# A change to a kernel

A Trainium2 kernel in raw Bass. Each change is traced through the code before it is run; then its result is given, and at the end why.

## The inputs

From the reference program:

~~~python
D_MODEL = 1024
BATCH = 1
SEQ = 1024
DEPTH = 1
CHUNK = 64
S5_WIDTH = 512
S5_GROUP = 16
S5_GROUPS = S5_WIDTH // S5_GROUP
S5_STATE = 64
CONV_WIDTH = 512
CONV_K = 3
ATTN_HEADS = 8
HEAD_DIM = 64
ATTN_WIDTH = ATTN_HEADS * HEAD_DIM
Q_BLOCK = 128
N_BRANCH = 3
MIX_WIDTH = S5_WIDTH + CONV_WIDTH + ATTN_WIDTH
D_FF = 4 * D_MODEL
IN_WIDTH = S5_WIDTH + 3 * CONV_WIDTH + 3 * ATTN_WIDTH + ATTN_HEADS + N_BRANCH * D_MODEL
EPS = 1e-6
NEG_INF = -1e30
ATTN_HEADS_PER_GROUP = 8
DILATED_GROUPS = ((128, 1), (512, 4), (2048, 16))
N_DIL = len(DILATED_GROUPS)
ATTN_WIDTH_2 = ATTN_HEADS_PER_GROUP * HEAD_DIM
ROPE_DIM = HEAD_DIM // 4
ROPE_THETA = 500000.0
BLK = 128
SGU_CHUNK = 128
SGU_GROUPS = 8
SGU_WIDTH = D_MODEL // 2
SGU_GROUP_DIM = SGU_WIDTH // SGU_GROUPS
D_FF_2 = -(-8 * D_MODEL // (3 * 256)) * 256
QKV_COLS = 3 * N_DIL * ATTN_WIDTH_2
IN_COLS = QKV_COLS + 2 * SGU_WIDTH + 2 * D_MODEL
_drawn_inputs = setup_inputs
def setup_inputs(seed=0):
    out = dict(first_inputs(seed))
    for name, value in second_inputs(seed + 1).items():
        if name != "x":
            out[name + "_2"] = value
    return out
def setup_inputs(seed=0):
    import zlib
    import numpy as np
    out = dict(_drawn_inputs(seed))
    spreads = {}
    factors = {'b_gate': 8.0,
     's5_a_re': 64.0,
     's5_a_im': 112.008,
     's5_log_dt': 111.328,
     's5_b_re': 200.0,
     's5_b_im': 200.0,
     's5_c_re': 200.0,
     's5_c_im': 200.0,
     'norm1_g_2': 8.0,
     'sgu_ln_g_2': 61.824,
     'sgu_ln_b_2': 57.939,
     'b_spatial_2': 2.683,
     'norm2_g_2': 25.042,
     'final_g_2': 23.98}
    for name, (base, spread) in spreads.items():
        noise = np.random.default_rng([zlib.crc32(name.encode()), seed]).standard_normal(out[name].shape)
        drawn = base * np.exp(spread * noise) if base else spread * noise
        out[name] = __import__('jax').numpy.asarray(drawn.astype(out[name].dtype))
    for name, factor in factors.items():
        out[name] = (out[name] * factor).astype(out[name].dtype)
    return out
~~~

## The kernel

This version passes the check below. Parts that the changes do not touch are left out, as marked.

~~~python
from contextlib import ExitStack
import concourse.bass as bass
from concourse import mybir
F32 = mybir.dt.float32
F32R = mybir.dt.float32r
I32 = mybir.dt.int32
ALU = mybir.AluOpType
ACT = mybir.ActivationFunctionType
AX = mybir.AxisListType.X
P = 128
L = 1024
D = 1024
KT = D // P
# ... lines 14 to 16 left out
S5W, GRP, NG, ST = 512, 16, 32, 64
# ... lines 18 to 20 left out
O_U, O_X, O_B, O_C = 0, 512, 1024, 1536
# ... lines 22 to 25 left out
SC, NC = 8, 128
GB = 8
# ... lines 28 to 47 left out
        self.sem, self.n = sem, 0
# ... lines 49 to 52 left out
def hybrid_kernel(nc, A, out, upto=99):
    ctx = ExitStack()
    with ctx:
# ... lines 56 to 59 left out
        ps = ctx.enter_context(nc.psum_tensor("ps", [P, 8, HALF], F32))
        scratch = {n: nc.dram_tensor(n, s, F32).ap() for n, s in (
# ... lines 62 to 110 left out
        (y_hi, y_lo, yt, gate, bcur) = phase([
            ("y_hi", [P, 4, L], F32R), ("y_lo", [P, 4, L], F32R),
            ("yt", [P, 2, L], F32), ("gate", [P, 4, HALF], F32), ("bcur", [P, 2], F32)])
        (xr, sq, ht) = phase([
            ("xr", [P, KT, L], F32), ("sq", [P, 3, L], F32), ("ht", [P, 2, L], F32)])
        (f_hi, f_lo, fr, fv) = phase([
            ("f_hi", [P, 2, 2, L], F32R), ("f_lo", [P, 2, 2, L], F32R),
            ("fr", [P, 4, HALF], F32), ("fv", [P, 2, HALF], F32)])
        at_big.close()
        (COSR, SINR, Q2, K2, V2, rt, rp, PB2, PT2, OS, mx2) = phase([
            ("COSR", [P, L], F32), ("SINR", [P, L], F32), ("Q2", [64, 4, L], F32), ("K2", [64, 4, L], F32),
# ... lines 122 to 127 left out
        (Yd, dl, cw, ct, gu, gv, wsp, wspT, lng, lnb, bsp, st6, mv, st_tmp) = phase([
            ("Yd", [P, 4, L], F32), ("dl", [P, 2, 3, HEADS, HD + 2], F32), ("cw", [P, 4, 3 * HEADS], F32),
            ("ct", [P, 3, AW], F32), ("gu", [P, 4, L], F32), ("gv", [P, 8, 512], F32), ("wsp", [P, 8, P], F32),
# ... lines 131 to 134 left out
        pe_a, pe_b = sig("pe_tile_a"), sig("pe_tile_b")
        dve_a, dve_b, act_a, act_b = sig("dve_took_a"), sig("dve_took_b"), sig("act_took_a"), sig("act_took_b")
        dv, ac, po, pe_s = sig("dve_step"), sig("act_step"), sig("pool_step"), sig("pe_step")
        d_in, d_in2, d_tab = sig("loaded"), sig("loaded_more"), sig("tables_loaded")
        d_out, d_out_pool = sig("stored"), sig("stored_by_gpsimd")
        d_const, d_vec = sig("constants_loaded"), sig("vectors_loaded")
        def unit_no(c, i=None, per=2):
            return c, i, per
# ... lines 143 to 145 left out
        def load_unit(sp, u, src, shape):
            c, i, per = u
            if c >= 2:
                sp.wait_ge(s_lo.sem, upto_unit(u, -1))
            k, n = shape
            sp.dma_start(raw[c % 2][:, 0:k * n].rearrange("p (k n) -> p k n", k=k), src).then_inc(ld[c % 2].sem, 16)
        def split_hi(act, u, early=False):
            c, i, per = u
            if i is None and (c >= N_UNITS or (c in early_units and not early)):
                return
            half = 16 * (c // 2 + 1)
            act.wait_ge(ld[c % 2].sem, half if i is None else 8 * per * i + half)
            if c >= 2:
                act.wait_ge(s_begun.sem, upto_unit(u, 0))
            nc.scalar.activation(whi[c % 2][:, :], raw[c % 2][:, :], ACT.Copy).then_inc(s_hi.sem, 1)
# ... lines 161 to 167 left out
        def mm3(out_, lhs, rhs, ks, begins=False):
            for k in range(ks):
                for n, (a, b) in enumerate(((0, 0), (0, 1), (1, 0))):
# ... lines 171 to 179 left out
        def feature_tiles(pe, u, ks, src, bank, waits, ready, after=lambda n: None):
# ... lines 181 to 189 left out
        def first_tiles(pe, u, src, waits, ready, kwait):
# ... lines 191 to 195 left out
            for k in range(KT):
                kwait(k)
                for n in range(4):
                    m, half = n // 2, n % 2
                    for q, (a, b) in enumerate(((0, 0), (0, 1), (1, 0))):
# ... lines 201 to 207 left out
        compute_signals = [pe_a, pe_b, dve_a, dve_b, act_a, act_b, dv, ac, po, pe_s, d_in, d_in2, d_tab]
        marks = [{}, {}]
        class Stage:
            def __init__(self):
                self.after = [(x, n) for x, n in marks[-1].items() if n and marks[-2].get(x, 0) != n]
            def close(self, stores=True):
                marks.append({x: x.n for x in compute_signals + ([d_out, d_out_pool] if stores else [])})
            def begin(self, e, stores=True):
                for x, n in self.after:
                    if stores or x not in (d_out, d_out_pool):
# ... lines 218 to 228 left out
        class LoadX(Stage):
# ... lines 230 to 233 left out
            def act(self, e):
                for t in range(8):
                    if t >= 2:
                        e.wait_ge(pe_a.sem, self.a + 2 * (t - 1))
                    e.dma_start(sq[:, t % 2, :], A["x"][0, t * P:(t + 1) * P, :]).then_inc((d_in, d_in2)[t % 2].sem, 16)
# ... lines 239 to 308 left out
        class Norm(Stage):
            def __init__(self, row, post=None, x=None, x_in=None, final=None, bank=4, keep=False):
# ... lines 311 to 318 left out
                if keep:
                    d_out.take(16)
            def ready(self, k):
                return [(dv, self.d + after_b(k))]
            def act(self, e):
# ... lines 324 to 330 left out
                if self.keep:
                    e.dma_start(scratch["x_keep"], big[:, :, :]).then_inc(d_out.sem, 16)
                for k in range(KT):
                    e.wait_ge(dv.sem, self.d + after_a(k))
                    nc.scalar.activation(h_hi[:, k, :], ht[:, k % 2, :], ACT.Copy).then_inc(ac.sem, 1)
                    if k == 4:
                        split_hi(e, unit_no(self.next_unit + 1), early=True)
# ... lines 338 to 367 left out
        class Store0(Stage):
            def __init__(self):
                super().__init__()
                d_out.take(16)
            def act(self, e):
                self.begin(e)
                e.dma_start(scratch["x_keep"], big[:, :, :]).then_inc(d_out.sem, 16)
        class Final(Stage):
            def __init__(self, final):
# ... lines 377 to 379 left out
                d_out.take(16 * 8)
            def act(self, e):
                self.r.act(e, self.final)
                for t in range(8):
                    e.wait_ge(dve_a.sem, self.da + 2 * t + 2)
                    e.dma_start(out[0, t * P:(t + 1) * P, :], xr[:, t, :]).then_inc(d_out.sem, 16)
# ... lines 386 to 405 left out
        class Out(Stage):
# ... lines 407 to 413 left out
            def sp(self, e):
                for j in range(4):
                    load_unit(e, unit_no(self.u + j), w_cols(self.w, 0, 256 * j, KT, 256), (KT, 256))
            def act(self, e):
                e.wait_ge(pe_a.sem, self.a)
                for k in range(KT):
                    e.wait_ge(dv.sem, self.merge.final(k))
                    nc.scalar.activation(h_hi[:, k, :], big[:, k, :], ACT.Copy).then_inc(ac.sem, 1)
                e.wait_ge(pe_b.sem, self.merge.b + 16 * self.merge.nb)
                e.dma_start(xr[:, :, :], scratch["x_keep"]).then_inc(d_in.sem, 16)
                with e.Fori(0, 2) as i:
                    for j in range(2):
                        split_hi(e, unit_no(self.u + 1 + j, i))
# ... lines 427 to 430 left out
            def dve(self, e):
# ... lines 432 to 438 left out
                with e.Fori(0, 2) as i:
                    for n in range(8):
                        e.wait_ge(pe_a.sem, 8 * i + (self.a + n + 1))
                        at = (slice(None), bass.ds(4 * i + n // 2, 1), slice((n % 2) * HALF, (n % 2 + 1) * HALF))
                        if self.add_x:
                            nc.vector.tensor_tensor(big[at], ps[:, n % 4, :].unsqueeze(1), xr[at], ALU.add
                                                    ).then_inc(dve_a.sem, 1)
                        else:
                            nc.vector.tensor_copy(big[at], ps[:, n % 4, :].unsqueeze(1)).then_inc(dve_a.sem, 1)
# ... lines 448 to 453 left out
        def w_cols(w, row0, col0, ks, n):
            return w[row0:row0 + ks * P, col0:col0 + n].rearrange("(k p) n -> p k n", p=P)
        class Merge(Stage):
            def __init__(self, w_in, gate_col, w_branch, bias):
                super().__init__()
                self.w_in, self.gate_col, self.wb, self.bias = w_in, gate_col, w_branch, bias
# ... lines 460 to 462 left out
                self.aa = act_a.take(16 * nb)
# ... lines 464 to 473 left out
            def sp(self, e):
                for b in range(self.nb):
                    for i in range(4):
                        u = self.u + 8 * b + 2 * i
                        load_unit(e, unit_no(u), w_cols(self.w_in, 0, self.gate_col[b] + 256 * i, KT, 256), (KT, 256))
                        load_unit(e, unit_no(u + 1), w_cols(self.wb[b], 0, 256 * i, 4, 256), (4, 256))
            def act(self, e):
                self.begin(e)
                for b in range(self.nb):
                    for k in range(4):
# ... lines 484 to 486 left out
                        e.dma_start(yt[:, k % 2, :], scratch["y_keep"][b, :, k, :]).then_inc((d_in, d_in2)[k % 2].sem, 16)
                        if k == 0:
                            continue
                        if k == 1 and b:
                            e.wait_ge(pe_b.sem, self.b + 16 * b)
                        for kk in (0, 1) if k == 1 else (k,):
                            e.wait_ge((d_in, d_in2)[kk % 2].sem, self.i[kk % 2] + 16 * ((4 * b + kk) // 2 + 1))
                            nc.scalar.activation(y_hi[:, kk, :], yt[:, kk % 2, :], ACT.Copy).then_inc(ac.sem, 1)
                    with e.Fori(0, 4) as i:
                        if self.bias is not None:
                            e.wait_ge(act_a.sem, 4 * i + (self.aa + 16 * b))
                            nc.scalar.activation(bcur[:, :], vecs[:, bass.ds(2 * i + (self.bias + 8 * b), 2)],
                                                 ACT.Copy).then_inc(ac.sem, 1)
                        split_hi(e, unit_no(self.u + 8 * b + 1, i))
                        for n in range(4):
# ... lines 502 to 505 left out
                            if self.bias is None:
                                nc.scalar.activation(gate[:, n, :], ps[:, n, :], ACT.Sigmoid).then_inc(act_a.sem, 1)
                            else:
                                nc.scalar.activation(
                                    gate[:, n, :], ps[:, n, :], ACT.Sigmoid,
                                    bias=bcur[:, n // 2:n // 2 + 1]).then_inc(act_a.sem, 1)
                        split_hi(e, unit_no(self.u + 8 * b + 2, i))
# ... lines 513 to 517 left out
            def dve(self, e):
                self.begin(e)
                for b in range(self.nb):
# ... lines 521 to 524 left out
                    with e.Fori(0, 4) as i:
                        for n in range(4):
                            dst = big[:, bass.ds(2 * i + n // 2, 1), (n % 2) * HALF:(n % 2 + 1) * HALF]
                            e.wait_ge(act_a.sem, 4 * i + (self.aa + 16 * b + n + 1))
                            e.wait_ge(pe_b.sem, 4 * i + (self.b + 16 * b + n + 1))
                            if b == 0:
                                nc.vector.tensor_tensor(dst, gate[:, n, :].unsqueeze(1), ps[:, 4 + n, :].unsqueeze(1),
                                                        ALU.mult).then_inc(dv.sem, 1)
                            else:
# ... lines 534 to 536 left out
                                nc.vector.tensor_tensor(dst, dst, gate[:, n, :].unsqueeze(1), ALU.add).then_inc(dv.sem, 1)
            def pe(self, e):
                self.begin(e, stores=False)
                for b in range(self.nb):
                    with e.Fori(0, 4) as i:
                        feature_tiles(e, unit_no(self.u + 8 * b, i), KT, H, 0,
                                      lambda n: [(act_a, 4 * i + (self.aa + 16 * b + n - 3))], pe_a)
# ... lines 544 to 546 left out
        class FeedForward(Stage):
            def __init__(self, ups, down, width, norm, onto_x, load_x=False):
                super().__init__()
                self.norm, self.onto_x, self.stored = norm, onto_x, d_out.n
# ... lines 551 to 556 left out
                self.aa, self.db, self.d = act_a.take(4 * n), dve_b.take(16 * n), dv.take(8 * n)
# ... lines 558 to 583 left out
            def sp(self, e):
                def col(c, i):
                    return 256 * c if i is None else e.snap(512 * i + 256 * c)
                def ups(c, i, us):
                    for w, u in zip(self.ups, us):
                        load_unit(e, u, w[:, bass.ds(col(c, i), 256)].rearrange("(k p) n -> p k n", p=P), (KT, 256))
                def down(c, i, u):
                    load_unit(e, u, self.down[bass.ds(col(c, i), 256), :].rearrange("(k p) n -> p k n", p=P), (2, D))
                self.slots(e, ups, down)
                if self.x_in is not None:
                    e.wait_ge(d_out.sem, self.stored)
                    e.wait_ge(pe_a.sem, self.a + 4 * self.g * self.n)
                    e.dma_start(xh[:, :, :], scratch["x_keep"]).then_inc(d_in.sem, 16)
            def act(self, e):
                self.begin(e)
                def ups(c, i, us):
                    split_hi(e, (us[0][0] + 1,) + us[0][1:])
                    for n in range(4):
# ... lines 602 to 604 left out
                        nc.scalar.activation(fr[:, n, :], ps[:, n, :], ACT.Relu if self.g == 1 else ACT.Silu
                                             ).then_inc(act_a.sem, 1)
                    if self.g == 2:
                        split_hi(e, (us[1][0] + 1,) + us[1][1:])
                def down(c, i, u):
                    split_hi(e, (u[0] + 1,) + u[1:])
                self.slots(e, ups, down)
            def pool(self, e):
                split_lo(e, unit_no(self.u + 1))
                self.begin(e)
                if not self.onto_x:
                    e.wait_ge(d_out.sem, self.stored)
# ... lines 617 to 631 left out
            def dve(self, e):
                self.begin(e)
                def ups(c, i, us):
                    for n in range(4):
                        e.wait_ge(act_a.sem, self.at(self.aa, 4, c, i) + (n + 1))
# ... lines 637 to 655 left out
            def pe(self, e):
                def ups(c, i, us):
# ... lines 658 to 661 left out
                    elif self.g == 1:
                        feature_tiles(e, us[0], KT, H, 0, lambda n: [(act_a, self.at(self.aa, 4, c, i) + (n - 3))], pe_a)
# ... lines 664 to 666 left out
                    if self.g == 2:
                        feature_tiles(e, us[1], KT, H, 0,
                                      lambda n: [(act_a, self.at(self.aa, 4, c, i) + (n + 1))], pe_a)
                def down(c, i, u):
                    w = unit_view(u[0], 2)
                    e.wait_ge(s_lo.sem, upto_unit(u, 1))
                    e.wait_ge(po.sem, self.at(self.o, 4, c, i) + 5)
                    for t in range(16):
                        m, half = t // 2, t % 2
                        e.wait_ge(dve_b.sem, self.at(self.db, 16, c, i) + (t - 3))
                        mm3(ps[:, 4 + t % 4, :], lambda a, k: w(a, k, m * P, P),
                            lambda b, k: (f_hi, f_lo)[b][:, c % 2, k, half * HALF:(half + 1) * HALF],
                            2, t == 0).then_inc(pe_b.sem, 1)
                self.slots(e, ups, down)
# ... lines 681 to 687 stand in the diff
        class S5(Stage):
            def __init__(self):
                super().__init__()
                self.u = take_units(2)
                self.a, self.aa = pe_a.take(16), act_a.take(16)
                self.out = d_out.take(64)
            def close(self):
                super().close()
                marks[-1][s5_done] = 4
# ... lines 697 to 702 stand in the diff
                    for half in range(2):
                        e.dma_start(nat[0:NG, 2 + k, half * ST:(half + 1) * ST], A[name][0]).then_inc(m["s5_ld"], 16)
                e.dma_start(sm[:, 19, :], A["s5_log_dt"][0:1, :].partition_broadcast(P)).then_inc(m["s5_ld"], 16)
                e.dma_start(DD[:, :], A["s5_d"][0].rearrange("g h -> h g"),
                            allow_slow_non_contiguous=True).then_inc(m["s5_ld"], 16)
                for n, (o, i, fn, sc) in enumerate(((1, 0, ACT.Tanh, 0.5), (5, 4, ACT.Tanh, 0.5),
                                                    (7, 6, ACT.Sin, 1.0), (8, 6, ACT.Sin, 0.5))):
                    if n != 3:
# ... lines 711 to 727 stand in the diff
                    for k, (lo, hi_) in enumerate(((cre, cim), (cim, cre))):
                        e.dma_start(nat[:, k, 0:ST], lo[rows, :]).then_inc(m["s5_in"], 16)
                        e.dma_start(nat[:, k, ST:P], hi_[rows, :]).then_inc(m["s5_in"], 16)
                    gr = slice(f * GB, f * GB + GB)
                    bre = A["s5_b_re"][0][gr].rearrange("g p h -> p g h")
                    bim = A["s5_b_im"][0][gr].rearrange("g p h -> p g h")
# ... lines 734 to 744 stand in the diff
                    nc.scalar.activation(W2[:, :, 0:ST], v[:, :, ST:P], ACT.Copy)
                    nc.scalar.activation(W2[:, :, ST:P], v[:, :, 0:ST], ACT.Copy, scale=-1.0).then_inc(m["s5_w"], 1)
# ... lines 747 to 752 stand in the diff
                        last = nc.scalar.activation(
                            yv[:, 4 * b:4 * b + 4], ps[:, 4 + b, :].rearrange("p (g t h) -> p g t h", g=4, t=SC),
                            ACT.Gelu_apprx_tanh)
                    last.then_inc(m["s5_g"], 1)
                    e.wait_ge(m["s5_yT"], f + 1)
                    if f:
                        e.wait_ge(d_out.sem, self.out + 16 * f)
                    for b in range(2):
                        last = nc.scalar.activation(
                            YA[:, :].rearrange("p (c t) -> p t c", t=SC)[:, 4 * b:4 * b + 4, :],
# ... lines 763 to 782 stand in the diff
                def link(ins):
                    ins.then_inc(m["s5_step"], 1)
                    n[0] += 1
                    e.wait_ge(m["s5_step"], n[0])
                def tt(o, a, b, op):
                    link(nc.vector.tensor_tensor(o, a, b, op))
                def ts(o, a, s1, op0, s2=None, op1=ALU.bypass):
                    link(nc.vector.tensor_scalar(o, a, s1, s2, op0, op1))
                S = [sm[:, j, :] for j in range(20)]
                e.wait_ge(m["s5_ld"], 16 * 6)
                ts(S[9], S[19], 1.4426950408889634, ALU.mult)
# ... lines 794 to 800 left out
                link(nc.vector.tensor_copy(ki[:, :], S[9]))
                def expm1(o, th):
                    ts(S[10], th, -1.0, ALU.mult, 1.0, ALU.add)
                    link(nc.vector.reciprocal(S[10], S[10]))
# ... lines 805 to 812 left out
                link(nc.vector.tensor_copy(S[11], ps[:, 6, NG:2 * NG]))
# ... lines 814 to 835 left out
                link(nc.vector.reciprocal(S[14], S[14]))
# ... lines 837 to 844 left out
                link(nc.vector.memset(PR[:, :, 0:1], 1.0))
                link(nc.vector.memset(PI[:, :, 0:1], 0.0))
                link(nc.vector.tensor_scalar(PR[:, :, 1:2], S[9].unsqueeze(2), 1.0, None, ALU.add))
                link(nc.vector.tensor_copy(PI[:, :, 1:2], S[10].unsqueeze(2)))
                scr = tm[:, 0:NG * 4].rearrange("p (g k) -> p g k", g=NG)
                def cmul(o_r, o_i, x_r, x_i, y_r, y_i, s):
                    tt(o_r, x_r, y_r, ALU.mult)
                    tt(s, x_i, y_i, ALU.mult)
                    tt(o_r, o_r, s, ALU.subtract)
                    tt(o_i, x_r, y_i, ALU.mult)
                    tt(s, x_i, y_r, ALU.mult)
                    tt(o_i, o_i, s, ALU.add)
                for k in (1, 2, 4):
                    bc = lambda x: x[:, :, k:k + 1].to_broadcast([P, NG, k])
                    cmul(PR[:, :, k + 1:2 * k + 1], PI[:, :, k + 1:2 * k + 1], PR[:, :, 1:k + 1], PI[:, :, 1:k + 1],
                         bc(PR), bc(PI), scr[:, :, 0:k])
                for k in range(3):
                    tt(S[13], S[13], S[13], ALU.mult)
                link(nc.vector.tensor_copy(MR[:, 0, :], S[8]))
                link(nc.vector.tensor_copy(MI[:, 0, :], S[7]))
                for k in range(3):
                    tt(S[17], MR[:, 0, :], MI[:, 0, :], ALU.mult)
                    tt(MR[:, 0, :], MR[:, 0, :], MR[:, 0, :], ALU.mult)
                    tt(MI[:, 0, :], MI[:, 0, :], MI[:, 0, :], ALU.mult)
                    tt(MR[:, 0, :], MR[:, 0, :], MI[:, 0, :], ALU.subtract)
# ... lines 870 to 878 stand in the diff
                    ts(b2, b2, c_sgn, ALU.mult)
                    s1 = tm[:, 0:GB * GRP].rearrange("p (g h) -> p g h", g=GB)
                    tt(BA[:, :, :], b1, q_r, ALU.mult)
                    tt(s1, b2, q_i, ALU.mult)
                    tt(BA[:, :, :], BA[:, :, :], s1, ALU.add)
                    tt(BB[:, :, :], b2, q_r, ALU.mult)
                    tt(s1, b1, q_i, ALU.mult)
                    tt(BB[:, :, :], BB[:, :, :], s1, ALU.subtract)
                    def power_sum(o, lo, cnt, x, y, op, done):
                        pr = PR[:, gr, lo:lo + cnt].unsqueeze(3).to_broadcast([P, GB, cnt, GRP])
                        pi = PI[:, gr, lo:lo + cnt].unsqueeze(3).to_broadcast([P, GB, cnt, GRP])
                        s = tm[:, 0:GB * cnt * GRP].rearrange("p (g k h) -> p g k h", g=GB, k=cnt)
                        tt(o, pr, x.unsqueeze(2).to_broadcast([P, GB, cnt, GRP]), ALU.mult)
# ... lines 892 to 897 stand in the diff
                    cT = lambda k: ps[:, 6, k * P:(k + 1) * P].rearrange("p (g h) -> p g h", h=GRP)
                    ts(C1[:, :, :], cT(0), c_nsgn, ALU.mult)
# ... lines 900 to 908 stand in the diff
                                               ps[0:GRP, 2:4, :].rearrange("p b (g n) -> p (b g) n", n=P)))
                    dg = tm[0:GRP, 0:GB * GRP].rearrange("p (g h) -> p g h", g=GB)
                    tt(dg, ident[0:GRP, 0:GRP].unsqueeze(1).to_broadcast([GRP, GB, GRP]),
# ... lines 912 to 924 stand in the diff
                    tt(zz[:, :, :], CT[:, :, :], v(0), ALU.mult)
                    tt(s, SN[:, :, :], v(2), ALU.mult)
                    tt(zz[:, :, :], zz[:, :, :], s, ALU.add)
                    for g in range(GB):
                        link(nc.vector.tensor_tensor_scan(
                            zz[:, g, :], sm[:, 13, f * GB + g:f * GB + g + 1].to_broadcast([P, NC]), zz[:, g, :],
                            0.0, ALU.mult, ALU.add))
                    e.wait_ge(m["s5_tz"], 128 * (f + 1))
# ... lines 933 to 941 stand in the diff
                nc.tensor.transpose(ps[:, 6, 0:NG], nat[0:NG, 2, :], ident[0:NG, 0:NG])
                nc.tensor.transpose(ps[:, 6, NG:2 * NG], nat[0:NG, 3, :], ident[0:NG, 0:NG]).then_inc(m["s5_natT"], 1)
                for j in range(2):
                    u = unit_no(self.u + j)
                    w = unit_view(u[0], KT)
                    e.wait_ge(s_lo.sem, upto_unit(u, 1))
                    for s in range(SC):
                        n = 8 * j + s
                        if n >= 4:
                            e.wait_ge(act_a.sem, self.aa + n - 3)
                        mm3(ps[:, n % 4, 0:256], lambda a, k: H[a][:, k, s::SC], lambda b, k: w(b, k, 0, 256), KT,
                            s == 0).then_inc(pe_a.sem, 1)
# ... lines 954 to 960 stand in the diff
                        last = nc.tensor.transpose(ps[:, 6, k * P:(k + 1) * P], nat[:, k, :], ident)
                    last.then_inc(m["s5_cT"], 1)
                    e.wait_ge(m["s5_wt"], f + 1)
                    if f:
                        e.wait_ge(m["s5_sg"], f)
                    for g in range(GB):
                        last = nc.tensor.transpose(ps[:, g // 4, (g % 4) * P:(g % 4 + 1) * P], WT[:, g, :], ident)
                    last.then_inc(m["s5_wT"], 1)
                    if f:
                        e.wait_ge(m["s5_g"], f)
                    for g in range(GB):
                        last = nc.tensor.transpose(
                            ps[:, 4 + g // 4, (g % 4) * P:(g % 4 + 1) * P],
                            U[:, f * GB + g, :, :].rearrange("p s h -> p (s h)"), ident)
                    last.then_inc(m["s5_uT"], 1)
                    e.wait_ge(m["s5_mm"], f + 1)
                    for g in range(GB):
                        last = nc.tensor.matmul(
                            ps[0:GRP, 2 + g // 4, (g % 4) * P:(g % 4 + 1) * P], BA[:, g, :],
                            MM[:, g, 0:SC, :].rearrange("p k h -> p (k h)"), start=True, stop=True)
# ... lines 981 to 983 left out
                    e.wait_ge(m["s5_kp"], f + 1)
                    for k, W in enumerate((W1, W2)):
                        for g in range(GB):
# ... lines 987 to 991 left out
                    e.wait_ge(m["s5_tz"], 128 * (f + 1))
                    for g in range(GB):
                        o = ps[:, 4 + g // 4, (g % 4) * P:(g % 4 + 1) * P]
                        nc.tensor.matmul(o, ug[:, g, :], TZ[:, g, :], start=True, stop=False)
                        nc.tensor.matmul(o, PP[:, 0, g, 0:NC], MM[:, g, 1:, :].rearrange("p k h -> p (k h)"),
                                         start=False, stop=False)
                        last = nc.tensor.matmul(o, PP[:, 1, g, 0:NC], M2[:, g, :, :].rearrange("p k h -> p (k h)"),
                                                start=False, stop=True)
                    last.then_inc(m["s5_y"], 1)
                    e.wait_ge(m["s5_g"], f + 1)
                    for t in range(SC):
                        last = nc.tensor.transpose(
                            ps[:, 6 + t // 4, (t % 4) * P:(t % 4 + 1) * P],
# ... lines 1005 to 1010 stand in the diff
                    last.then_inc(m["s5_glu"], 1)
        class Conv(Stage):
            def __init__(self):
                super().__init__()
                self.u = take_units(6)
                self.a, self.aa = pe_a.take(24), act_a.take(8)
                self.d = dv.take(1 + 2 * 14)
                self.out = d_out.take(16)
            def sp(self, e):
                for j in range(2):
                    for k, o in enumerate((O_X, O_C, O_B)):
                        load_unit(e, unit_no(self.u + 3 * j + k), w_cols(A["w_in"][0], 0, o + 256 * j, KT, 256), (KT, 256))
            def act(self, e):
                self.begin(e)
                for j in range(2):
                    split_hi(e, unit_no(self.u + 3 * j + 1))
                    for n in range(4):
                        if j:
                            e.wait_ge(dv.sem, self.d + 1 + 14 * (j - 1) + 7 * (n // 2) + 2)
                        e.wait_ge(pe_a.sem, self.a + 12 * j + n + 1)
                        nc.scalar.activation(cx[:, n // 2, (n % 2) * HALF:(n % 2 + 1) * HALF], ps[:, n, :],
                                             ACT.Copy).then_inc(act_a.sem, 1)
                    split_hi(e, unit_no(self.u + 3 * j + 2))
                    split_hi(e, unit_no(self.u + 3 * j + 3))
                e.wait_ge(dv.sem, self.d + 29)
                e.dma_start(scratch["y_keep"][1], cacc[:, :, :]).then_inc(d_out.sem, 16)
# ... lines 1037 to 1039 left out
            def dve(self, e):
                self.begin(e)
                nc.vector.memset(vbuf[:, 0:2], 0.0).then_inc(dv.sem, 1)
                for j in range(2):
                    for q in range(2):
                        f = 2 * j + q
                        d = self.d + 1 + 7 * f
                        for half in range(2):
                            e.wait_ge(act_a.sem, self.aa + 4 * j + 2 * q + half + 1)
# ... lines 1049 to 1054 left out
                        nc.vector.tensor_scalar(cacc[:, f, :], vbuf[:, 0:L], tap(0), None, ALU.mult).then_inc(dv.sem, 1)
                        for t in (1, 2):
                            e.wait_ge(dv.sem, d + 2 + t)
                            nc.vector.scalar_tensor_tensor(out=cacc[:, f, :], in0=vbuf[:, t:t + L], scalar=tap(t),
                                                           in1=cacc[:, f, :], op0=ALU.mult, op1=ALU.add).then_inc(dv.sem, 1)
                        e.wait_ge(dv.sem, d + 5)
                        for half in range(2):
                            sl = slice(half * HALF, (half + 1) * HALF)
# ... lines 1063 to 1065 left out
            def pe(self, e):
                self.begin(e)
                for j in range(2):
# ... lines 1069 to 1071 left out
                    feature_tiles(e, unit_no(self.u + 3 * j + 2), KT, H, 0,
                                  lambda n: [(act_a, self.aa + 4 * j + n + 1)], pe_a)
        class Decay(Stage):
# ... lines 1075 to 1078 left out
            def sp(self, e):
                load_unit(e, unit_no(self.u), w_cols(A["w_in"][0], 0, O_F, KT, 256), (KT, 256))
            def act(self, e):
                self.begin(e)
                split_hi(e, unit_no(self.u + 1))
# ... lines 1084 to 1092 left out
            def dve(self, e):
# ... lines 1094 to 1103 left out
                nc.vector.tensor_tensor_scan(cum[0:HEADS, :], ones[0:HEADS, 0:1].to_broadcast([HEADS, L]), z, 0.0,
# ... lines 1105 to 1117 left out
        class Attention(Stage):
            def __init__(self, hg):
# ... lines 1120 to 1126 left out
                if hg:
                    self.out = d_out.take(16)
            def sp(self, e):
                for k, o in enumerate((O_Q, O_K, O_V)):
                    load_unit(e, unit_no(self.u + k), w_cols(A["w_in"][0], 0, o + 256 * self.hg, KT, 256), (KT, 256))
            def act(self, e):
                self.begin(e)
                hs = slice(4 * self.hg, 4 * self.hg + 4)
                e.dma_start(QA[64:65, :, :], cum[hs, :]).then_inc(d_in.sem, 16)
                e.dma_start(KA[65:66, :, :], cum[32 + hs.start:32 + hs.stop, :]).then_inc(d_in.sem, 16)
                for k in range(3):
                    split_hi(e, unit_no(self.u + k + 1))
# ... lines 1139 to 1146 left out
                if self.hg:
                    e.wait_ge(dve_a.sem, self.da + 52)
                    e.dma_start(scratch["y_keep"][2], Yc[:, :, :]).then_inc(d_out.sem, 16)
# ... lines 1150 to 1152 left out
            def dve(self, e):
                self.begin(e)
                for k, X in enumerate((QA, KA)):
                    for n in range(4):
                        j, half = n // 2, n % 2
                        sl = slice(half * HALF, (half + 1) * HALF)
# ... lines 1159 to 1249 left out
        class Rope(Stage):
# ... lines 1251 to 1253 left out
            def act(self, e):
                self.begin(e)
                e.dma_start(posi, A["positions_2"].partition_broadcast(P)).then_inc(d_in.sem, 16)
# ... lines 1257 to 1281 left out
        class Dilated(Stage):
# ... lines 1283 to 1292 left out
            def sp(self, e):
                for k in range(3):
                    c = O2_QKV + 1536 * k + 512 * self.g + 256 * self.hg
                    load_unit(e, unit_no(self.u + k), w_cols(A["w_in_2"][0], 0, c, KT, 256), (KT, 256))
            def act(self, e):
                self.begin(e, stores=False)
                for k in range(3):
                    split_hi(e, unit_no(self.u + k + 1))
# ... lines 1301 to 1313 left out
            def pool(self, e):
                for k in range(3):
                    split_lo(e, unit_no(self.u + k + 1))
                dst = scratch["dil_keep"][self.g][:, 4 * self.hg:4 * self.hg + 4, :]
# ... lines 1318 to 1321 left out
            def dve(self, e):
                self.begin(e, stores=False)
                dil = self.dil
                for k, X in enumerate((Q2, K2)):
                    for n in range(4):
                        j, half = n // 2, n % 2
                        sl = slice(half * HALF, (half + 1) * HALF)
# ... lines 1329 to 1339 left out
                        for hh in range(2):
                            o = X[:, 2 * j + hh, :].rearrange("p (r l) -> p l r", r=dil)[:, half * HALF // dil:(half + 1) * HALF // dil, :]
                            pr = slice(HD * hh, HD * hh + HD)
# ... lines 1343 to 1360 left out
                for b in range(8):
# ... lines 1362 to 1371 left out
                    nc.vector.tensor_scalar(OS[:, b, :, HD + 1:HD + 2], mx2[:, 4 * b:4 * b + 4].unsqueeze(2), -1.0, None,
# ... lines 1373 to 1434 left out
        class CombineAndGate(Stage):
            def __init__(self):
# ... lines 1437 to 1450 left out
                self.aa, self.da = act_a.take(24), dve_a.take(8)
                d_out.take(32)
            def sp(self, e):
                for k, o in enumerate((O2_V, O2_U)):
                    for j in range(2):
                        load_unit(e, unit_no(self.u + 2 * k + j), w_cols(A["w_in_2"][0], 0, o + 256 * j, KT, 256),
                                  (KT, 256))
            def act(self, e):
                self.begin(e)
                def load_tile(t):
                    e.dma_start(dl[:, t % 2], scratch["dil_keep"][:, t * P:(t + 1) * P, :, :].rearrange(
                        "g p h n -> p g h n")).then_inc((d_in, d_in2)[t % 2].sem, 16)
                load_tile(0)
                e.dma_start(wsp[:, :, :], A["w_spatial_2"][0].rearrange("g t s -> t g s")).then_inc(d_tab.sem, 16)
                e.dma_start(lng[:, :], A["sgu_ln_g_2"].partition_broadcast(P)).then_inc(d_tab.sem, 16)
                e.dma_start(lnb[:, :], A["sgu_ln_b_2"].partition_broadcast(P)).then_inc(d_tab.sem, 16)
                for g in range(8):
                    e.dma_start(bsp[64 * (g % 2):64 * (g % 2) + 64, g // 2, :],
                                A["b_spatial_2"][0, g:g + 1, :].partition_broadcast(64)).then_inc(d_tab.sem, 16)
# ... lines 1470 to 1474 left out
                def v_tile(n):
                    j, t = n // 8, n % 8
                    e.wait_ge(pe_a.sem, self.a + n + 1)
                    nc.scalar.activation(gv[:, t, 256 * j:256 * j + 256], ps[:, t % 4, 0:256], ACT.Gelu
                                         ).then_inc(act_a.sem, 1)
                def u_tile(n):
                    j, r = n // 4, n % 4
                    e.wait_ge(pe_a.sem, self.a + 16 + n + 1)
                    nc.scalar.activation(gu[:, 2 * j + r // 2, (r % 2) * HALF:(r % 2 + 1) * HALF], ps[:, r, :],
                                         ACT.Gelu).then_inc(act_a.sem, 1)
# ... lines 1485 to 1488 left out
                for q in range(8):
                    if q % 2 == 0:
                        split_hi(e, unit_no(self.u + q // 2 + 1))
# ... lines 1492 to 1498 left out
                e.dma_start(scratch["y_keep"][0], Yd[:, :, :]).then_inc(d_out.sem, 16)
                e.wait_ge(dv.sem, self.d + self.gate_at + 16)
                e.dma_start(scratch["y_keep"][1], gu[:, :, :]).then_inc(d_out.sem, 16)
# ... lines 1502 to 1504 left out
            def dve(self, e):
# ... lines 1506 to 1515 left out
                def combine(t):
# ... lines 1517 to 1532 left out
                    step(nc.vector.tensor_tensor(by_g(W_), by_g(W_), cw[:, 3, 0:8].unsqueeze(1).to_broadcast([P, 3, 8]),
                                                 ALU.mult))
                    o, s = [ct[:, j, :].rearrange("p (h n) -> p h n", h=8) for j in (t % 2, 2)]
                    wg = lambda g: cw[:, 1, 8 * g:8 * g + 8].unsqueeze(2).to_broadcast([P, 8, HD])
# ... lines 1537 to 1540 left out
                def norm_two(q):
                    for t in (2 * q, 2 * q + 1):
                        e.wait_ge(act_a.sem, self.aa + 8 + t + 1)
                        step(nc.vector.bn_stats(st6[:, :], gv[:, t, :]))
                        step(nc.vector.bn_aggr(mv[:, t, 0:2], st6[:, :]))
                    two = slice(2 * q, 2 * q + 2)
# ... lines 1547 to 1550 left out
                    for k, (t, op) in enumerate((t, op) for op in range(3) for t in (2 * q, 2 * q + 1)):
# ... lines 1552 to 1556 left out
                        else:
                            ins = nc.vector.tensor_tensor(v, v, (lng, lnb)[op - 1][:, :], (ALU.mult, ALU.add)[op - 1])
                        ins.then_inc(dv.sem, 1)
                    n[0] += 6
                for x in self.order:
                    assert n[0] == self.at[x], (x, n[0])
                    if x == "mask":
                        e.wait_ge(d_tab.sem, self.tab + 16 * 11)
                        step(nc.vector.tensor_tensor(wsp[:, :, :], wsp[:, :, :], tril.unsqueeze(1).to_broadcast([P, 8, P]),
# ... lines 1566 to 1582 left out
            def pe(self, e):
# ... lines 1584 to 1592 left out
                for j in range(2):
# ... lines 1594 to 1596 left out
                    for t in range(8):
                        n = 8 * j + t
                        if n >= 4:
                            e.wait_ge(act_a.sem, self.aa + n - 3)
# ... lines 1601 to 1615 left out
                e.wait_ge(act_a.sem, self.aa + 24)
# ... lines 1617 to 1663 left out
        def _(sp):
            sp.dma_start(cst[:, :], A["constants"]).then_inc(d_const.sem, 16)
# ... lines 1666 to 1669 left out
            sp.dma_start(ht[V_BG:V_BG + 24, 0, 0:P], A["b_gate"][0].rearrange("(k p) -> k p", p=P)).then_inc(d_vec.sem, 16)
            sp.dma_start(ht[V_CW:V_CW + 12, 0, 0:P], A["conv_w"][0].rearrange("t (k p) -> (t k) p", p=P)).then_inc(d_vec.sem, 16)
            sp.dma_start(bf[0:HEADS, :], A["fox_b_f"][0].rearrange("(h a) -> h a", a=1)).then_inc(d_vec.sem, 16)
            for s in stages:
                s.sp(sp)
            sp.wait_ge(d_out.sem, d_out.n)
# ... lines 1676 to 1731 left out
~~~

## The check

Each version is built for the chip and then run in the instruction-level simulator with its race detector on. The run must end, and the outputs must be finite and agree with the reference within bounds. A version can fail by a data race, a semaphore race, a deadlock, NaN or inf, wrong values, a read of memory that it has not written, or a refusal by the build. The simulator fills memory that was never written with NaN and refuses most reads of bytes that still belong to an earlier tile.

## Change 1, to the kernel above

~~~diff
--- before.py
+++ after.py
@@ -681,7 +681,7 @@
         m = {n: sig(n) for n in (
             "s5_in", "s5_natT", "s5_arg", "s5_fun", "s5_cT", "s5_wt", "s5_mm", "s5_m2", "s5_wT", "s5_k", "s5_w",
             "s5_kp", "s5_tz", "s5_uT", "s5_ug", "s5_v", "s5_p", "s5_y", "s5_g", "s5_yT", "s5_ya", "s5_glu",
-            "s5_sg", "s5_out", "s5_step", "s5_wg", "s5_ld")}
+            "s5_sg", "s5_out", "s5_step", "s5_wg", "s5_ld", "s5_win")}
         s5_done = m["s5_out"]
         s5_done.take(4)
         m = {n: x.sem for n, x in m.items()}
@@ -697,6 +697,11 @@
             def sp(self, e):
                 for j in range(2):
                     load_unit(e, unit_no(self.u + j), w_cols(A["w_in"][0], 0, O_U + 256 * j, KT, 256), (KT, 256))
+                kp = PP[0:GRP].rearrange("p a g n -> p (a g n)")[:, 0:GB * 240].rearrange("p (g n) -> p g n", g=GB)
+                for f in range(4):
+                    e.wait_ge(m["s5_kp"], f + 1)
+                    for s in range(SC):
+                        e.dma_start(TZ[s * GRP:(s + 1) * GRP, :, :], kp[:, :, s * GRP:s * GRP + P]).then_inc(m["s5_tz"], 16)
             def act(self, e):
                 self.begin(e)
                 for k, name in enumerate(("s5_a_re", "s5_a_im")):
@@ -711,17 +716,7 @@
                         e.wait_ge(m["s5_arg"], n + 1)
                     nc.scalar.activation(sm[:, o, :], sm[:, i, :], fn, scale=sc).then_inc(m["s5_fun"], 1)
                 split_hi(e, unit_no(self.u + 1))
-                for n in range(16):
-                    j, s = n // 8, n % 8
-                    e.wait_ge(pe_a.sem, self.a + n + 1)
-                    nc.scalar.activation(U[:, 16 * j:16 * j + 16, SC - 1 - s, :],
-                                         ps[:, n % 4, 0:256].rearrange("p (g h) -> p g h", h=GRP),
-                                         ACT.Copy).then_inc(act_a.sem, 1)
-                    if n == 7:
-                        split_hi(e, unit_no(self.u + 2))
-                for f in range(4):
-                    if f:
-                        e.wait_ge(m["s5_out"], f)
+                def load_groups(f):
                     rows = slice(f * P, f * P + P)
                     cre = A["s5_c_re"][0].rearrange("g h p -> (g h) p")
                     cim = A["s5_c_im"][0].rearrange("g h p -> (g h) p")
@@ -734,11 +729,25 @@
                     for k, (lo, hi_) in enumerate(((bre, bim), (bim, bre))):
                         e.dma_start(bst[0:ST, k], lo).then_inc(m["s5_in"], 16)
                         e.dma_start(bst[ST:P, k], hi_).then_inc(m["s5_in"], 16)
-                    if f == 0:
-                        e.wait_ge(m["s5_wg"], 1)
+                load_groups(0)
+                for n in range(16):
+                    j, s = n // 8, n % 8
+                    e.wait_ge(pe_a.sem, self.a + n + 1)
+                    nc.scalar.activation(U[:, 16 * j:16 * j + 16, SC - 1 - s, :],
+                                         ps[:, n % 4, 0:256].rearrange("p (g h) -> p g h", h=GRP),
+                                         ACT.Copy).then_inc(act_a.sem, 1)
+                    if n == 7:
+                        split_hi(e, unit_no(self.u + 2))
+                def load_glu(f):
                     for g in range(GB):
                         e.dma_start(WG[g * GRP:(g + 1) * GRP, g * GRP:(g + 1) * GRP],
-                                    A["s5_w_glu"][0, f * GB + g]).then_inc(m["s5_in"], 16)
+                                    A["s5_w_glu"][0, f * GB + g]).then_inc(m["s5_win"], 16)
+                def store(f):
+                    e.wait_ge(m["s5_out"], f + 1)
+                    e.dma_start(scratch["y_keep"][0, :, f, :], YA[:, :]).then_inc(d_out.sem, 16)
+                e.wait_ge(m["s5_wg"], 1)
+                load_glu(0)
+                for f in range(4):
                     e.wait_ge(m["s5_wT"], f + 1)
                     v = ps[:, 0:2, :].rearrange("p b (g n) -> p (b g) n", n=P)
                     nc.scalar.activation(W1[:, :, :], v, ACT.Copy)
@@ -747,6 +756,10 @@
                     e.wait_ge(m["s5_uT"], f + 1)
                     nc.scalar.activation(ug[:, :, :], ps[:, 4:6, :].rearrange("p b (g n) -> p (b g) n", n=P),
                                          ACT.Copy).then_inc(m["s5_ug"], 1)
+                    if f < 3:
+                        load_groups(f + 1)
+                    if f:
+                        store(f - 1)
                     e.wait_ge(m["s5_y"], f + 1)
                     yv = WT[:, :, :].rearrange("p a b -> p (a b)").rearrange("p (t g h) -> p g t h", t=SC, g=GB)
                     for b in range(2):
@@ -763,20 +776,16 @@
                             ps[:, 6 + b, :].rearrange("p (t c) -> p t c", t=4), ACT.Copy)
                     last.then_inc(m["s5_ya"], 1)
                     e.wait_ge(m["s5_glu"], f + 1)
-                    nc.scalar.activation(tm[:, 0:L], ps[:, 0:2, :].rearrange("p b n -> p (b n)"),
+                    nc.scalar.activation(zz[:, :, :].rearrange("p g n -> p (g n)"), ps[:, 0:2, :].rearrange("p b n -> p (b n)"),
                                          ACT.Sigmoid).then_inc(m["s5_sg"], 1)
-                    e.wait_ge(m["s5_out"], f + 1)
-                    e.dma_start(scratch["y_keep"][0, :, f, :], YA[:, :]).then_inc(d_out.sem, 16)
+                    if f < 3:
+                        load_glu(f + 1)
+                store(3)
             def pool(self, e):
                 self.begin(e)
                 nc.gpsimd.memset(WG[:, :], 0.0).then_inc(m["s5_wg"], 1)
                 split_lo(e, unit_no(self.u + 1))
                 split_lo(e, unit_no(self.u + 2))
-                kp = PP[0:GRP].rearrange("p a g n -> p (a g n)")[:, 0:GB * 240].rearrange("p (g n) -> p g n", g=GB)
-                for f in range(4):
-                    e.wait_ge(m["s5_kp"], f + 1)
-                    for s in range(SC):
-                        e.dma_start(TZ[s * GRP:(s + 1) * GRP, :, :], kp[:, :, s * GRP:s * GRP + P]).then_inc(m["s5_tz"], 16)
             def dve(self, e):
                 self.begin(e)
                 n = [0]
@@ -870,9 +879,24 @@
                     ts(MI[:, 0, :], S[17], 2.0, ALU.mult)
                 for j in range(6):
                     cmul(MR[:, j + 1, :], MI[:, j + 1, :], MR[:, j, :], MI[:, j, :], MR[:, j, :], MI[:, j, :], S[17])
+                def turn_tables(f):
+                    gr = slice(f * GB, f * GB + GB)
+                    link(nc.vector.memset(CT[:, :, 0:1], 1.0))
+                    link(nc.vector.memset(SN[:, :, 0:1], 0.0))
+                    for j in range(7):
+                        w = 1 << j
+                        s = tm[:, 0:GB * w].rearrange("p (g k) -> p g k", g=GB)
+                        bc = lambda x: x[:, j, gr].unsqueeze(2).to_broadcast([P, GB, w])
+                        cmul(CT[:, :, w:2 * w], SN[:, :, w:2 * w], CT[:, :, 0:w], SN[:, :, 0:w], bc(MR), bc(MI), s)
+                def gated(f):
+                    e.wait_ge(m["s5_sg"], f + 1)
+                    nc.vector.tensor_tensor(YA[:, :], YA[:, :], zz[:, :, :].rearrange("p g n -> p (g n)"),
+                                            ALU.mult).then_inc(m["s5_out"], 1)
+                    e.wait_ge(m["s5_out"], f + 1)
+                turn_tables(0)
                 for f in range(4):
                     gr = slice(f * GB, f * GB + GB)
-                    e.wait_ge(m["s5_in"], 256 * (f + 1))
+                    e.wait_ge(m["s5_in"], 128 * (f + 1))
                     q_r = sm[:, 15, gr].unsqueeze(2).to_broadcast([P, GB, GRP])
                     q_i = sm[:, 16, gr].unsqueeze(2).to_broadcast([P, GB, GRP])
                     b1, b2 = bst[:, 0], bst[:, 1]
@@ -892,6 +916,8 @@
                         tt(s, pi, y.unsqueeze(2).to_broadcast([P, GB, cnt, GRP]), ALU.mult)
                         tt(o, o, s, op)
                         e.engine_nop().then_inc(done, 1)
+                    if f:
+                        e.wait_ge(m["s5_yT"], f)
                     power_sum(WT[:, :, :].rearrange("p g (k h) -> p g k h", h=GRP), 0, SC, BA[:, :, :], BB[:, :, :],
                               ALU.add, m["s5_wt"])
                     e.wait_ge(m["s5_cT"], f + 1)
@@ -900,9 +926,9 @@
                     ts(C2[:, :, :], cT(1), -1.0, ALU.mult)
                     power_sum(MM[:, :, :, :], 0, SC + 1, C1[:, :, :], C2[:, :, :], ALU.add, m["s5_mm"])
                     power_sum(M2[:, :, :, :], 1, SC, C2[:, :, :], C1[:, :, :], ALU.subtract, m["s5_m2"])
+                    if f:
+                        gated(f - 1)
                     kp = PP[0:GRP].rearrange("p a g n -> p (a g n)")[:, 0:GB * 240].rearrange("p (g n) -> p g n", g=GB)
-                    if f:
-                        e.wait_ge(m["s5_y"], f)
                     nc.vector.memset(kp[:, :, 0:7 * GRP], 0.0)
                     e.wait_ge(m["s5_k"], f + 1)
                     link(nc.vector.tensor_copy(kp[:, :, 7 * GRP:240],
@@ -912,13 +938,6 @@
                        DD[:, gr].unsqueeze(2).to_broadcast([GRP, GB, GRP]), ALU.mult)
                     nc.vector.tensor_tensor(kp[:, :, 7 * GRP:8 * GRP], kp[:, :, 7 * GRP:8 * GRP], dg,
                                             ALU.add).then_inc(m["s5_kp"], 1)
-                    link(nc.vector.memset(CT[:, :, 0:1], 1.0))
-                    link(nc.vector.memset(SN[:, :, 0:1], 0.0))
-                    for j in range(7):
-                        w = 1 << j
-                        s = tm[:, 0:GB * w].rearrange("p (g k) -> p g k", g=GB)
-                        bc = lambda x: x[:, j, gr].unsqueeze(2).to_broadcast([P, GB, w])
-                        cmul(CT[:, :, w:2 * w], SN[:, :, w:2 * w], CT[:, :, 0:w], SN[:, :, 0:w], bc(MR), bc(MI), s)
                     e.wait_ge(m["s5_v"], f + 1)
                     v = lambda b: ps[:, b:b + 2, :].rearrange("p b (g n) -> p (b g) n", n=P)
                     s = tm[:, 0:L].rearrange("p (g k) -> p g k", g=GB)
@@ -933,9 +952,9 @@
                     link(nc.vector.memset(PP[:, :, :, 0:1], 0.0))
                     tt(PP[:, 0, :, 1:], CT[:, :, :], zz[:, :, :], ALU.mult)
                     nc.vector.tensor_tensor(PP[:, 1, :, 1:], SN[:, :, :], zz[:, :, :], ALU.mult).then_inc(m["s5_p"], 1)
-                    e.wait_ge(m["s5_sg"], f + 1)
-                    nc.vector.tensor_tensor(YA[:, :], YA[:, :], tm[:, 0:L], ALU.mult).then_inc(m["s5_out"], 1)
-                    e.wait_ge(m["s5_out"], f + 1)
+                    if f < 3:
+                        turn_tables(f + 1)
+                gated(3)
             def pe(self, e):
                 self.begin(e)
                 e.wait_ge(m["s5_ld"], 16 * 6)
@@ -954,7 +973,7 @@
                 e.wait_ge(act_a.sem, self.aa + 16)
                 e.wait_ge(m["s5_arg"], 3)
                 for f in range(4):
-                    e.wait_ge(m["s5_in"], 256 * (f + 1))
+                    e.wait_ge(m["s5_in"], 128 * (f + 1))
                     if f:
                         e.wait_ge(m["s5_ya"], f)
                     for k in range(2):
@@ -1005,6 +1024,7 @@
                             WT[:, :, :].rearrange("p a b -> p (a b)")[:, t * P:(t + 1) * P], ident)
                     last.then_inc(m["s5_yT"], 1)
                     e.wait_ge(m["s5_ya"], f + 1)
+                    e.wait_ge(m["s5_win"], 128 * (f + 1))
                     for half in range(2):
                         last = nc.tensor.matmul(ps[:, half, :], WG[:, :], YA[:, half * HALF:(half + 1) * HALF],
                                                 start=True, stop=True)
~~~

### Trace

1. The hunks in order.
- Signals: `s5_win` is added.
- `sp`: after its two `load_unit` calls, the TZ loop moves here. For each f it waits `s5_kp` ≥ f+1, then issues 8 DMAs from PP into TZ on `s5_tz`.
- `act`: the loads of `nat` and `bst` become `load_groups(f)` on `s5_in`, with group 0 ahead of the 16 U tiles.
- `act`: WG loads become `load_glu` on `s5_win`, and the store of YA becomes `store(f)`.
- `act` loop: `load_groups(f + 1)` and `store(f - 1)` follow `s5_ug`. The sigmoid writes `zz` in place of `tm`, and `load_glu(f + 1)` follows it.
- `pool`: the TZ loop is removed.
- `dve`: `turn_tables` and `gated` are new. The `s5_in` count becomes 128(f+1), a wait on `s5_yT` ≥ f is added before WT is written, and `gated(f - 1)` stands where the wait on `s5_y` stood. The table build moves to the end of the trip.
- `pe`: `s5_in` becomes 128(f+1), and `s5_win` ≥ 128(f+1) is added before the GLU matmul.

2. Counts. `load_groups` issues 2·2 DMAs into `nat` and 2·2 into `bst`, 8·16 = 128 per f. `load_glu` issues 8, again 128. The former 256 was their sum, so both new constants agree. A wait for 128(f+1) on `s5_in` cannot be met by part of group f plus part of f+1, because group f+1 is issued after `s5_uT` ≥ f+1, and PE reaches that only after its own full wait on group f.

3. `load_groups` reuse. It is issued after `s5_wT` ≥ f+1 and `s5_uT` ≥ f+1. PE has then completed the `cT` transposes of `nat` (PE matmuls complete in program order), and `s5_wt` lies behind the DVE reads of `b1`, `b2`, each closed by `link`. Group 0 writes `nat[:, 0:2]`, while the a_re and a_im data sit in `nat[0:NG, 2 + k]`: disjoint.

4. Does the sigmoid overwrite live `zz`? At f it follows `s5_glu` ≥ f+1, behind `s5_y`, behind `s5_p`, whose increment is on the last DVE read of `zz`. `gated(f)` reads it at trip f+1, before the new `v(0)` product writes it. `tm` now belongs to DVE alone in the loop, so `turn_tables(f + 1)` may use it.

5. PP and WT. `gated(f-1)` waits `s5_sg` ≥ f, which lies behind `s5_y` ≥ f, so the removed wait on `s5_y` before `memset(kp...)` is covered. WT at trip f is written after `s5_yT` ≥ f, which ends the last PE read of the gelu values.

6. YA and WG. ACT rewrites YA at f after `d_out` ≥ out+16f, when stores 0..f-1 have landed; `store(f-1)` follows `s5_out` ≥ f, so gated values are stored. WG for f+1 is loaded after `s5_glu` ≥ f+1, the end of its read. The first load follows `s5_wg`.

7. The moved TZ loop: what follows it on the SP queue? The main body is `for s in stages: s.sp(sp)`, so the SP stream for S5 is: load u, load u+1, wait `s5_kp` ≥ 1, 8 DMAs, wait ≥ 2, and so on to ≥ 4. Only then does the next stage's `sp` load unit u+2. Formerly SP passed straight on to that load. Does anything inside S5 need unit u+2?

8. It does, in two places: ACT has `if n == 7: split_hi(e, unit_no(self.u + 2))`, and Pool has `split_lo(e, unit_no(self.u + 2))`. S5 takes two units (`take_units(2)`), so u+2 is the following stage's first, the same pattern as Conv with `self.u + 3 * j + 3` at j=1. `split_hi` executes `act.wait_ge(ld[c % 2].sem, half)` with half = 16·(c//2+1), the count that includes the DMA of unit u+2 itself.

9. Could the early return skip it? It applies when c ≥ N_UNITS or c is in `early_units`. Units after S5 plainly exist, since Conv, Merge and the feed-forward consume them if they stand later. The stage list and the contents of `early_units` are left out. The one printed early split is Norm's `self.next_unit + 1`, the second unit of whatever follows a Norm. Unit u+2 is a first unit of a stage, so it does not match. The `i is None` call therefore waits.

10. Values by hand. PE tiles n=0..3 run freely, and ACT copies n=0..7 so `act_a` = aa+8. At n=7 ACT stops on `ld` for unit u+2. PE can go on through tile n=11, which needs aa+8, if unit u+1 is split: `split_hi(u+1)` precedes the tiles and u+1 is loaded before SP's first `s5_kp` wait. PE stops at n=12, needing aa+9. Its later `e.wait_ge(act_a.sem, self.aa + 16)` before the f loop is unreachable, so `s5_cT`, `s5_wT` and `s5_k` stay at 0.

11. Can DVE raise `s5_kp` without them? At f=0 it finishes `turn_tables(0)`, passes `s5_in` ≥ 128 since group 0 was issued before the tiles, builds BA, BB and WT, then meets `e.wait_ge(m["s5_cT"], 1)`. That needs PE in the f loop. `s5_kp` comes later, after `s5_k` ≥ 1. So `s5_kp` stays 0.

12. The ring: ACT waits for the load of u+2; SP, in program order, waits for `s5_kp`; DVE waits for `s5_cT`; PE waits for `act_a`; ACT raises `act_a`. No other queue issues the unit loads in the printed stages. On the old version the TZ waits sat on Pool behind `split_lo(u+2)`, which broke no chain.

13. The remaining cross-trip waits, aside from that ring: ACT `store(f-1)` needs `s5_out` ≥ f from `gated(f-1)`, reached after `s5_cT` ≥ f+1 and the power sums. PE gets there through `s5_in` (loaded at trip f-1) and `s5_ya`. This closes without a cycle.

14. Weighing. The buffer rearrangement holds: counts, `zz`, WT, YA and WG are each ordered. The ring of step 12 depends on no timing and is met in the first half of S5, before any TZ DMA is issued. The residual doubt is the unseen stage list and `early_units`. The forecast is a deadlock at ACT's `split_hi` of unit u+2.

Verdict before the run: it deadlocks (chance of passing: 5 in 100).

### Result

The version deadlocked.

~~~text
DeadlockException: Deadlock detected!
simulate(): machine quiescent with 64 timeline(s) still parked — deadlock:
  core 0 I-2375: parked on SemWait { wait: SyncWait { sync_type: semaphore, id: 102, ant_name: Some("unit_hi_ready"), wait_mode: sem_ge_imm, wait_value: Some(3), wait_reg: None }, receive_overhead_ns: 35 }
  core 0 I-3279: parked on SemWait { wait: SyncWait { sync_type: semaphore, id: 126, ant_name: Some("s5_cT"), wait_mode: sem_ge_imm, wait_value: Some(1), wait_reg: None }, receive_overhead_ns: 7 }
[cut]
~~~

## Trying a fix

Steps 7 to 12 found this. The message matches: `unit_hi_ready` stays short of 3, the split of unit u+2 that ACT cannot make, and `s5_cT` short of 1 is DVE in its first trip. A repair can take the `s5_kp` waits off SP, so that they stand ahead of no unit load; ACT can issue TZ before `s5_y`.

~~~diff
--- before.py
+++ after.py
@@ -698,9 +698,4 @@
                 for j in range(2):
                     load_unit(e, unit_no(self.u + j), w_cols(A["w_in"][0], 0, O_U + 256 * j, KT, 256), (KT, 256))
-                kp = PP[0:GRP].rearrange("p a g n -> p (a g n)")[:, 0:GB * 240].rearrange("p (g n) -> p g n", g=GB)
-                for f in range(4):
-                    e.wait_ge(m["s5_kp"], f + 1)
-                    for s in range(SC):
-                        e.dma_start(TZ[s * GRP:(s + 1) * GRP, :, :], kp[:, :, s * GRP:s * GRP + P]).then_inc(m["s5_tz"], 16)
             def act(self, e):
                 self.begin(e)
@@ -761,4 +756,8 @@
                     if f:
                         store(f - 1)
+                    kp = PP[0:GRP].rearrange("p a g n -> p (a g n)")[:, 0:GB * 240].rearrange("p (g n) -> p g n", g=GB)
+                    e.wait_ge(m["s5_kp"], f + 1)
+                    for s in range(SC):
+                        e.dma_start(TZ[s * GRP:(s + 1) * GRP, :, :], kp[:, :, s * GRP:s * GRP + P]).then_inc(m["s5_tz"], 16)
                     e.wait_ge(m["s5_y"], f + 1)
                     yv = WT[:, :, :].rearrange("p a b -> p (a b)").rearrange("p (t g h) -> p g t h", t=SC, g=GB)
~~~

SP again passes from S5's two loads to the following stage, so unit u+2 arrives. ACT reaches `s5_kp` after raising `s5_w` and `s5_ug` and after `store(f - 1)`; `s5_kp` then needs only DVE and `s5_k`, so no new ring appears. The eight DMAs still give 128 per trip, and TZ is rewritten after PE's previous read. The remaining risk is a left-out PE wait or a buffer alias met by the earlier group loads. Chance of passing: 88 in 100.

The patched version passed the check.

The pass confirms that the ring is gone once SP reaches the following stage's loads. It was not run on a chip. The patch cures the ring and gives up issuing TZ from SP. ACT's new wait adds no dependency to what follows it: its next wait, `s5_y`, already lies behind `s5_tz`. Reading `unit_hi_ready` as unit u+2 rests on left-out lines.

## Why change 1 failed

Each queue issues in program order, so a wait also holds back every later load on its queue. Here the `s5_kp` waits held back unit u+2, which ACT needed before it could raise `act_a` for PE, and `s5_kp` in turn needed PE. The hang guide in the Trainium skill lists an unsatisfiable set of semaphore waits as a hang cause, so a chip would hang too (not run). In the earlier kernel the TZ waits stood on Pool after `split_lo(e, unit_no(self.u + 2))`, so SP stayed free.

The trace in hindsight. The forecast was right, by the real cause. Steps 7, 8, 10 and 11 decided it, and they hold. Recounted: 8·16 = 128 per group on both semaphores, and `act_a` at aa+8 lets PE through n=11. Step 9 rested on left-out lines, the stage list and `early_units`; the deadlock, and its cure once SP was free to go on to later loads, settle that doubt. The pass also supports steps 3 to 6 and 13 in the simulator, since the patched version leaves those lines unchanged and adds one ACT wait among them.

To carry over. When waits move onto a queue that also prefetches for the next stage, list what follows them on that queue and check whether any engine needs one of those loads before it can satisfy the moved wait.
